# A change to a kernel

A Trainium2 kernel in raw Bass. Each change is traced through the code before it is run; then its result is given, and at the end why.

## The inputs

From the reference program:

~~~python
D_MODEL = 1024
BATCH = 1
SEQ = 256
DEPTH = 2
HEAD_DIM = 64
ROPE_DIM = HEAD_DIM // 4
ROPE_THETA = 500000.0
N_FOX_HEADS = 8
N_DSA_HEADS = 8
N_MOBA_HEADS = D_MODEL // HEAD_DIM
DSA_KV_RANK = 128
DSA_NOPE_DIM = HEAD_DIM - ROPE_DIM
DSA_V_DIM = HEAD_DIM
N_IDX_HEADS = 4
IDX_DIM = 64
DSA_TOPK_MAX = 256
MOBA_BLOCK = 256
MOBA_TOPB_MAX = 3
D_FF = 2816
CONV_WIDTH = 3
Q_BLOCK = 128
MOBA_Q_CHUNK = 16
EPS = 1e-6
N_EVEN = (DEPTH + 1) // 2
N_ODD = DEPTH // 2
FOX_WIDTH = N_FOX_HEADS * HEAD_DIM
DSA_WIDTH = N_DSA_HEADS * HEAD_DIM
EVEN_SIZES = (FOX_WIDTH, FOX_WIDTH, FOX_WIDTH, N_FOX_HEADS, DSA_WIDTH, DSA_KV_RANK, ROPE_DIM,
              N_IDX_HEADS * IDX_DIM, IDX_DIM, N_IDX_HEADS)
EVEN_IN_DIM = sum(EVEN_SIZES)
ODD_IN_DIM = 3 * N_MOBA_HEADS * HEAD_DIM
DEPTH_2 = 1
CHUNK = 64
QBLK = 128
P_DIM = 256
MLA_HEADS = 8
Q_LORA = 256
KV_LORA = 128
NOPE_D = 64
ROPE_D = 32
V_D = 64
ROPE_THETA_2 = 10000.0
ML_HEADS = 4
ML_HD = 128
ML_W = ML_HEADS * ML_HD
CONV_K = 4
def setup_inputs(seed=0):
    out = dict(first_inputs(seed))
    for name, value in second_inputs(seed + 1).items():
        if name != "x":
            out[name + "_2"] = value
    return out
def setup_inputs(seed=0):
    import zlib
    import numpy as np
    out = dict(_drawn_inputs(seed))
    spreads = {}
    factors = {'g_ckv': 4.686,
     'conv_b': 3.63,
     'q_norm_g_2': 3.416,
     'kv_norm_g_2': 2.883,
     'b_igate_2': 200.0,
     'b_router_group_2': 38.053,
     'b_router_expert_2': 15.023,
     'norm_ple_g_2': 68.219,
     'conv_b_2': 4.767,
     'mh_norm_g_2': 3.902,
     'ml_skip_2': 6.017,
     'norm_ffn_g_2': 3.465}
    for name, (base, spread) in spreads.items():
        noise = np.random.default_rng([zlib.crc32(name.encode()), seed]).standard_normal(out[name].shape)
        drawn = base * np.exp(spread * noise) if base else spread * noise
        out[name] = __import__('jax').numpy.asarray(drawn.astype(out[name].dtype))
    for name, factor in factors.items():
        out[name] = (out[name] * factor).astype(out[name].dtype)
    return out
~~~

## The kernel

This version passes the check below. Parts that the changes do not touch are left out, as marked.

~~~python
from contextlib import ExitStack
from itertools import chain, product
import numpy as np
import concourse.bass as bass
from concourse import mybir
ALU = mybir.AluOpType
ACT = mybir.ActivationFunctionType
F32 = mybir.dt.float32
F32R = mybir.dt.float32r
I32 = mybir.dt.int32
AX = mybir.AxisListType.X
P = 128
S = 256
DM = 1024
NEG = -1.0e30
LOW = -3.0e38
EPS = 1e-6
C_ID, C_U, C_ONE = 0, 128, 256
C_MA, C_MB = 384, 768
# ... lines 20 to 27 stand in the diff
def constants():
    c = np.zeros((P, C_W), np.float32)
    i = np.arange(P)
    c[:, C_ID:C_ID + P] = np.eye(P)
# ... lines 32 to 38 left out
    f = np.float32
    c[:, C_F1:C_F1 + 8] = f(500000.0) ** (-np.arange(0, 16, 2, dtype=f) / f(16))
# ... lines 41 to 47 stand in the diff
        self.sem, self.n = sem, 0
    def inc(self, ins):
        self.n += 1
        ins.then_inc(self.sem, 1)
        return self.n
    def hold(self, q):
        if self.n:
            q.wait_ge(self.sem, self.n)
# ... lines 56 to 58 left out
    def wait_ge(self, sem, value):
        if self.seen.get(sem.name, 0) < value:
            self.seen[sem.name] = value
            self.e.wait_ge(sem, value)
class Count:
    def __init__(self, sem):
        self.sem, self.n, self.at = sem, 0, {}
    def inc(self, ins, *name):
        self.n += 1
        self.at[name] = self.n
        ins.then_inc(self.sem, 1)
def build(nc, A, out):
    with ExitStack() as ctx:
        def sb(name, shape, dt=F32):
            return ctx.enter_context(nc.sbuf_tensor(name, shape, dt))
        def sem(name):
            return ctx.enter_context(nc.semaphore(name))
        bank = [ctx.enter_context(nc.psum_tensor(f"ps{i}", [P, 512], F32)) for i in range(8)]
        full = [sem(f"full{i}") for i in range(8)]
        drained = [sem(f"drained{i}") for i in range(8)]
        ring = sb("ring", [P, NU, UW])
        loaded = [sem(f"loaded{i}") for i in range(NU + NX)]
# ... lines 81 to 83 left out
        cst = sb("cst", [P, C_W])
# ... lines 85 to 102 left out
        rin = sb("rin", [P, 16])
# ... lines 104 to 112 left out
        at2 = sb("rt2", [P, 2, 256])
# ... lines 114 to 120 left out
        def opened(*shapes):
            room = ExitStack()
            stages[0] += 1
            return [room] + [room.enter_context(nc.sbuf_tensor(f"{n}_{stages[0]}", sh, dt)) for n, sh, dt in shapes]
        HH = (("hh", [P, 8, S], F32R), ("hl", [P, 8, S], F32R))
        QK = (("qT", [P, 8, S], F32), ("kT", [P, 8, S], F32))
        MH = (("mh", [P, 8, S], F32R), ("ml", [P, 8, S], F32R))
        W2 = (("wh", [P, 3, 1024], F32R), ("wl", [P, 3, 1024], F32R))
        PR = (("smb", [P, 3, 384], F32), ("pb", [P, 3, 384], F32), ("ptb", [P, 3, 384], F32))
        BIG = ("big", [P, 2, 3072], F32)
        SA = ("sA", [P, 2, 2048], F32)
        MBS = ("mb", [P, 2112], F32)
        wroom, wh, wl = opened(*W2)
        r1, big1, sA1, mb1, smb1, pb1, ptb1, tops = opened(BIG, SA, MBS, *PR, ("top", [P, 768], F32))
# ... lines 135 to 139 left out
        FF = (("ffh", [P, 22, S], F32R), ("ffl", [P, 22, S], F32R), ("ft", [P, 2, S], F32), ("gq", [P, 2, S], F32),
              ("low", [P, 4, S], F32))
        r1, hxf, ffh, ffl, ft, gq, low = opened(("hx", [P, 8, 2, S], F32R), *FF)
        r1.close()
        hhf, hlf = hxf[:, :, 0, :], hxf[:, :, 1, :]
        r1, big2, sA2, smb2, pb2, ptb2, qT2, kT2 = opened(BIG, ("sA", [P, 2, 1024], F32), *PR, *QK)
# ... lines 146 to 150 left out
        r1, big3, sA3, mb3, smb3, pb3, ptb3 = opened(("big", [P, 6656], F32), SA, MBS, *PR)
        r2, hh3, hl3 = opened(*HH)
        r2.close()
        r2, mh3, ml3 = opened(*MH)
        r2.close()
        r1.close()
# ... lines 157 to 167 stand in the diff
            ("gfl", [P, DM], F32), ("gap0", [P, DM], F32), ("gw2", [P, 2, 1024], F32R), ("gw3", [P, 10, 1024], F32R), *HH,
            ("sg", [P, 2, 1024], F32), ("gap1", [P, DM], F32), ("gw0", [P, 4, 1024], F32R))
        r1.close()
# ... lines 171 to 173 left out
        slot = [ring[:, i, :] for i in range(NU)] + [ringx[:, i, :] for i in range(NX)]
        units, chunks = [], []
# ... lines 176 to 227 left out
        u_um = unit("um", *[((lambda v, j=j: v[:, j * 512:(j + 1) * 512].rearrange("p (h e) -> p h e", h=4)),
                             A[n][0].rearrange("h d e -> d h e")) for j, n in enumerate(("w_mq_2", "w_mk_2", "w_mv_2"))])
        c_outm = split_of(rows_of(A["w_o_2"][0], 8), 1024)
        u_ple = unit("ple", (lambda v: v.rearrange("p (k n) -> p k n", k=2),
# ... lines 232 to 247 stand in the diff
        before = {}
        order = list(range(NU))
        for u, (_, parts) in enumerate(units):
# ... lines 251 to 260 left out
        def unit_in(q, u):
            k, v = place[u]
            q.wait_ge(loaded[k], v)
# ... lines 264 to 284 left out
        s_hm, s_mlo, s_mlh, s_mls = sem("hm_ready"), sem("mlo_ready"), sem("mlo_hi"), sem("mlo_split")
        s_hsb, s_hma = sem("hm_scale"), sem("hm_ready_act")
# ... lines 287 to 292 stand in the diff
        later, col = [], {}
        def small(dst, src):
            later.append((dst, src))
        def rows(name, tile, at, ap2d):
# ... lines 297 to 303 left out
        at = rows("fn0", 0, 8, rw(A["ffn_norm"][0]))
        at = rows("an1", 0, at, rw(A["attn_norm"][1]))
        at = rows("fn1", 0, at, rw(A["ffn_norm"][1]))
        at = rows("nm2", 0, at, rw(A["norm_mix_g_2"][0]))
        at = rows("fnl", 0, at, rw(A["final_norm"]))
        at = rows("nf2", 0, at, rw(A["norm_ffn_g_2"][0]))
        at = rows("np2", 0, at, rw(A["norm_ple_g_2"][0]))
        at = rows("qn2", 0, at, rw(A["q_norm_g_2"][0]))
        at = rows("kvn2", 0, at, rw(A["kv_norm_g_2"][0]))
        at = rows("cw2", 0, at, A["conv_w_2"][0].rearrange("k (r c) -> (k r) c", c=P))
        at = rows("cb2", 0, at, rw(A["conv_b_2"][0]))
        at = rows("mh2", 0, at, rw(A["mh_norm_g_2"][0]))
        NC0 = rows("sk2", 0, at, rw(A["ml_skip_2"][0]))
        for l in range(2):
            at = rows(f"cw{l}", 1 + l, 0, A["conv_w"][l].rearrange("k (r c) -> (k r) c", c=P))
# ... lines 319 to 337 left out
        turns, use = [0] * 8, {}
        rot = [0]
        def filled(q, *name):
            b, n = use[name]
            q.wait_ge(full[b], n + 1)
            return bank[b]
        def emptied(q, *name):
            b, n = use[name]
            q.wait_ge(drained[b], n + 1)
        def of(sems, *name):
            return sems[use[name][0]]
# ... lines 349 to 384 left out
        mxl, nm, den, deni = (v[:, :, 8:12] for v in (mxb, nbb, rs, rsi))
# ... lines 386 to 399 left out
        xhk, xlk = (v.rearrange("q t (k p) -> q t p k", p=P) for v in (xh, xl))
        xk = x[:, :, :].rearrange("q t (p k) -> q t p k", k=8)
        ur = cvr[:, :, :].rearrange("p a b -> p (a b)")[:, 0:288].rearrange("p (k n) -> p k n", k=8)
# ... lines 403 to 421 stand in the diff
        hsplit = {"an0": 0, "fn0": 8, "an1": 16, "fn1": 24, "nm2": 32, "np2": 40}
        rcol = {"an0": 0, "fn0": 2, "an1": 4, "fn1": 6, "mid": 8, "nm2": 10, "nf2": 12, "np2": 14}
        def rinv_of(name, t):
            return rin[:, rcol[name] + t:rcol[name] + t + 1]
        head_at = {h if h < 8 else h + 2: h for h in range(16)}
        G = {"fox": range(0, 8), "dsa": range(8, 16), "moba0": range(16, 24), "moba1": range(24, 32)}
# ... lines 428 to 435 left out
        def tensor(e):
# ... lines 437 to 446 left out
            def take(*name):
                rot[0] += 1
                return claim(rotation[rot[0] % len(rotation)], *name)
            def mm(o, l, r, start, stop):
                return e.matmul(o, l, r, start=start, stop=stop)
# ... lines 452 to 490 left out
            def tok_steps(name, norm, c0, width, hh, hl, h2, l2, banks2, fresh=False):
                for c in range(4):
                    wh_, wl_ = weights(c0 + c, h2, l2, 2)
                    if fresh and c == 0:
                        b2 = [claim(banks2[t], name, t) for t in range(2)]
# ... lines 496 to 646 left out
            def score_pair(name, qf, kf):
                def f(h):
                    hs = (h, h + 1)
                    b2 = [take("s", G[name][g]) for g in hs]
# ... lines 651 to 994 left out
            def score_ml(h):
                b, b2 = take("sd", h), claim(1, "s", G["ml"][h])
# ... lines 997 to 1000 left out
                mm(b2[:, P:384], mq[:, h, P:S], mk[:, h, :], True, True).then_inc(of(full, "s", G["ml"][h]), 1)
# ... lines 1002 to 1093 left out
            mm(b[:, 64:96], cst[:, C_ONE:C_ONE + P], msk[:, 1, :], False, True).then_inc(of(full, "rank"), 1)
            embed(1, 1)
            unit_done[u_ple] = (of(full, "ple", 1, 1), use["ple", 1, 1][1] + 1)
            def gather(g, part):
                if part == 0:
                    q.wait_ge(s_sel, g + 1)
                for m in range(2 * part, 2 * part + 2):
# ... lines 1101 to 1108 stand in the diff
                for j in range(4):
                    i, t = 2 * g + j // 2, j % 2
                    w = tr(b[:, j * P:(j + 1) * P], slots_of(i, t).bitcast(F32))
# ... lines 1112 to 1144 stand in the diff
                emptied(q, "gu", i)
                for m in range(2):
                    w = tr(b[:, m * P:(m + 1) * P], fa[:, i % 2, m * P:(m + 1) * P])
# ... lines 1148 to 1166 stand in the diff
                for n in range(2):
                    emptied(q, "dn", i, n)
                    for t in range(2):
# ... lines 1170 to 1196 stand in the diff
                tk = slice(t * P, (t + 1) * P)
                for n in range(2):
# ... lines 1199 to 1209 left out
        def scalar(e):
            q = Waits(e)
            hi = [0]
            def act(o, i, f, **kw):
                return e.activation(o, i, f, **kw)
            def copy(o, i):
                return e.activation(o, i, ACT.Copy)
            def split_hi(upto, h2):
                while hi[0] < upto:
                    c = hi[0]
                    u, half, n, _ = chunks[c]
                    src = unit_in(q, u)[:, half * n:(half + 1) * n]
                    if c >= 3:
                        q.wait_ge(*chunk_done[c - 3])
                    copy(h2[:, c % 3, 0:n], src).then_inc(w_hi, 1)
                    hi[0] += 1
            def evac(o, *name, rows=P, cols=512):
                b = filled(q, *name)
                copy(o, b[0:rows, 0:cols]).then_inc(of(drained, *name), 1)
# ... lines 1229 to 1263 left out
            def mix_hi(name, n, hi_):
                b = filled(q, name, n)
                copy(hi_, b[:, :]).then_inc(s_mhi, 1)
# ... lines 1267 to 1270 left out
            def evac_P(g, ptb):
# ... lines 1272 to 1274 left out
                copy(ptb[:, g % 3, :], b[:, 0:384]).then_inc(of(drained, "pt", g), 1)
            def logsig(r, a):
                q.wait_ge(s_lgd, 2 * r + 1)
                act(a, a, ACT.Exp).then_inc(s_lga, 1)
# ... lines 1279 to 1289 left out
            def side0():
# ... lines 1291 to 1293 left out
                act(lg[:, :, 0:8], lg[:, :, 0:8], ACT.Exp).then_inc(s_lga, 1)
# ... lines 1295 to 1405 left out
            def ffn(l):
# ... lines 1407 to 1426 left out
                def split(s):
# ... lines 1428 to 1498 left out
            def side2():
# ... lines 1500 to 1511 left out
                copy(kT3[64:96, :, :], b[64:96, 0:S].unsqueeze(1).to_broadcast([32, 8, S])).then_inc(of(drained, "krT2"), 1)
# ... lines 1513 to 1547 left out
            for h in range(4):
                b = filled(q, "mqk", h)
                copy(mq[:, h, :], b[:, 0:S])
                act(mk[:, h, :], b[:, S:2 * S], ACT.Copy, scale=float(128.0 ** -0.5)).then_inc(of(drained, "mqk", h), 1)
# ... lines 1552 to 1555 left out
            for i in range(15):
                if 2 <= i < 14:
                    evac_P(32 + i - 2, ptb3)
                if i < 12:
# ... lines 1560 to 1563 left out
                    else:
                        q.wait_ge(s_nb, g + 1)
                        act(smb3[:, g % 3, 0:P], smb3[:, g % 3, 0:P], ACT.Exp, bias=nm[:, 0, h:h + 1])
                        act(smb3[:, g % 3, P:384], smb3[:, g % 3, P:384], ACT.Exp, bias=nm[:, 1, h:h + 1]).then_inc(s_mlw, 1)
                        if h == 3:
                            act(em, nm, ACT.Exp).then_inc(s_em, 1)
# ... lines 1570 to 1573 left out
                if i == 11:
                    filled(q, "ml", 0)
                    b = filled(q, "ml", 1)
                    copy(mix[:, 1, 512:1024], b[:, :]).then_inc(of(drained, "ml", 1), 1)
# ... lines 1578 to 1601 left out
            for g in range(2):
                q.wait_ge(s_mlo, g + 1)
                copy(bank_of(mh3, 2 + g), mlo[:, g * 512:(g + 1) * 512]).then_inc(s_mlh, 1)
# ... lines 1605 to 1607 left out
            for n in range(2):
                emptied(q, (2, "out"), 0, n)
                copy(xhk[:, 0, 64 * n:64 * n + 64], xk[:, 0, 64 * n:64 * n + 64]).then_inc(s_xhi, 1)
            q.wait_ge(s_cl, CLATE)
            norm_T("nf2", hT)
            act(xg[:, 0, 0:4, :].rearrange("p k s -> p (k s)"), x[:, 0, :], ACT.Square, accum_out=st[:, 0:1]).then_inc(s_sq, 1)
            q.wait_ge(s_var, RV["nf2"])
            act(st[:, 16:18], st[:, 8:10], ACT.Sqrt).then_inc(s_std, 1)
            copy(xhk[:, 1], xk[:, 1]).then_inc(s_xhi, 1)
# ... lines 1617 to 1620 left out
            def gather(g, part):
# ... lines 1622 to 1627 left out
                w.then_inc(of(drained, "xg", g, m), 1)
            def slot_rows(g):
                if g % 2:
                    if g >= 2:
                        q.wait_ge(s_ys, 2 * g - 2)
                    evac(ScT[:, 2 * (g % 2):2 * (g % 2) + 2, :].rearrange("p a s -> p (a s)"), "ScT", g)
# ... lines 1634 to 1640 stand in the diff
            for t, n in ((0, 0), (0, 1), (1, 0)):
# ... lines 1642 to 1651 stand in the diff
                if i >= 2:
# ... lines 1653 to 1669 stand in the diff
                    b = filled(q, "dn", i, n)
                    if i >= 2:
                        q.wait_ge(s_ys, i - 1)
                    act(ysh[:, i % 2, n * 512:(n + 1) * 512], b[:, :], ACT.Copy, scale=wsl[:, i:i + 1]).then_inc(s_yh, 1)
# ... lines 1674 to 1701 left out
        def vector(e):
# ... lines 1703 to 1705 left out
            def tt(o, a, b, op):
                own.hold(q)
                return e.tensor_tensor(o, a, b, op)
            def ts(o, i, s1, s2, o1, o2=None):
                own.hold(q)
                if o2 is None:
                    return e.tensor_scalar(o, i, s1, None, o1)
                return e.tensor_scalar(o, i, s1, s2, o1, o2)
            def stt(o, a, s, b, o1, o2):
                own.hold(q)
                return e.scalar_tensor_tensor(out=o, in0=a, scalar=s, in1=b, op0=o1, op1=o2)
# ... lines 1717 to 1719 left out
            def cp(o, i):
                own.hold(q)
                return e.tensor_copy(o, i)
            def red(o, i, op):
                own.hold(q)
                return e.tensor_reduce(o, i, AX, op)
            def rcp(o, i):
                own.hold(q)
                return e.reciprocal(o, i)
            def evac(o, *name, rows=P, cols=512):
                b = filled(q, *name)
                cp(o, b[0:rows, 0:cols]).then_inc(of(drained, *name), 1)
            def split_lo(upto, h2, l2):
                while lo[0] < upto:
# ... lines 1734 to 1736 left out
                    tt(l2[:, c % 3, 0:n], slot[place[u][0]][:, half * n:(half + 1) * n], h2[:, c % 3, 0:n].bitcast(F32),
                       ALU.subtract).then_inc(w_split, 1)
                    lo[0] += 1
            def rinv(name, n, width, o):
                ts(st[:, 8:8 + n], st[:, 0:n], 1.0 / width, EPS, ALU.mult, ALU.add).then_inc(s_var, 1)
                q.wait_ge(s_std, RV[name])
                rcp(o, st[:, 16:16 + n]).then_inc(s_rstd, 1)
                q.wait_ge(s_rstd, RV[name])
            def norm_T(name, hh, hl=None, c0=None, h2=None, l2=None):
                if hl is not None:
                    split_lo(c0 + 1, h2, l2)
                for i in range(4):
# ... lines 1749 to 1751 left out
                    for j in range(2):
                        k = 2 * i + j
                        src = b[:, j * S:(j + 1) * S]
# ... lines 1755 to 1938 left out
            def top64(t):
                o0, kw = (0, P) if t == 0 else (P, S)
                s_, w_ = sc[:, o0:o0 + kw], wkb[:, o0:o0 + kw]
                src = s_
                for rnd in range(8):
# ... lines 1944 to 1948 left out
                    src = w_
# ... lines 1950 to 2030 left out
            def ffn(l):
# ... lines 2032 to 2063 left out
                def split(s):
# ... lines 2065 to 2194 left out
            cp(Ft, b[:, 0:8].rearrange("p (t h) -> p t h", t=2)).then_inc(of(drained, "cum2"), 1)
            q.wait_ge(s_lf, 2)
            tt(ab[:, :, :, 3:4], ig.unsqueeze(3), ab[:, :, :, 0:1], ALU.subtract).then_inc(s_ab, 1)
# ... lines 2198 to 2203 left out
            def ml_1(h, g):
# ... lines 2205 to 2213 left out
                ts(nm[:, :, h:h + 1], mxl[:, :, h:h + 1], -1.0, None, ALU.mult).then_inc(s_nb, 1)
# ... lines 2215 to 2222 left out
            def hm_steps():
                b = filled(q, "ml", 0)
                filled(q, "ml", 1)
                cp(hm[:, 0], b[:, :].rearrange("p (h d) -> p h d", d=P)).then_inc(of(drained, "ml", 0), 1)
# ... lines 2227 to 2248 left out
                rcp(st[:, 24:32], st[:, 16:24]).then_inc(s_rstd, 1)
                q.wait_ge(s_rstd, RV["mln"])
                own.inc(tt(hsc, st[:, 24:32].rearrange("p (t h) -> p t h", t=2), deni, ALU.mult))
                stt(hbi, bnm, -0.5, hsc, ALU.mult, ALU.mult).then_inc(s_hsb, 1)
# ... lines 2253 to 2304 left out
            for g in range(2):
                q.wait_ge(s_mlh, g + 1)
                tt(ml3[:, 4 + 2 * g:6 + 2 * g, :].rearrange("p k s -> p (k s)"), mlo[:, g * 512:(g + 1) * 512],
                   mh3[:, 4 + 2 * g:6 + 2 * g, :].rearrange("p k s -> p (k s)").bitcast(F32), ALU.subtract).then_inc(s_mls, 1)
# ... lines 2309 to 2315 stand in the diff
            def x_lo(t, h):
                q.wait_ge(s_xhi, 2 + t)
# ... lines 2318 to 2325 stand in the diff
            q.wait_ge(s_std, RV["nf2"])
            rcp(rin[:, 12:14], st[:, 16:18]).then_inc(s_rstd, 1)
# ... lines 2328 to 2330 left out
            for t in range(2):
                w = stt(rl_[:, t, 0:36], b[:, 36 * t:36 * t + 36], rinv_of("nf2", t), brt[:, :], ALU.mult, ALU.add)
            w.then_inc(of(drained, "route"), 1)
# ... lines 2334 to 2339 stand in the diff
            own.inc(tt(goh, goh, bc(mt, 4), ALU.not_equal))
            own.inc(ts(goh, goh, -1.0e30, None, ALU.mult))
            own.inc(tt(ing.rearrange("p t (g e) -> p t g e", e=8), rl5[:, :, 0:4, :],
                       goh.unsqueeze(3).to_broadcast([P, 2, 4, 8]), ALU.add))
# ... lines 2344 to 2351 left out
            own.inc(cp(i2, i8[:, :, 0:2]))
            io32 = cst[:, C_IO:C_IO + 32].unsqueeze(1).to_broadcast([P, 2, 32])
# ... lines 2354 to 2385 stand in the diff
                tt(gate_w[c][1], slot[place[u][0]][:, half * n:(half + 1) * n], gate_w[c][0].bitcast(F32),
                   ALU.subtract).then_inc(w_split, 1)
            def gather(g, part):
                m = 2 * part
                b = filled(q, "xg", g, m)
                if g >= 2:
                    filled(q, "gu", 2 * g - 3)
# ... lines 2393 to 2445 stand in the diff
                    b = filled(q, "dn", i, n)
                    q.wait_ge(s_yh, 2 * i + n + 1)
                    stt(ysl[:, i % 2, c], b[:, :], wsl[:, i:i + 1], ysh[:, i % 2, c].bitcast(F32), ALU.mult,
                        ALU.subtract).then_inc(of(drained, "dn", i, n), 1)
# ... lines 2450 to 2475 left out
            def last(t, n, width):
                c = slice(n * 512, n * 512 + width)
                stt(xs[:, t, c], x[:, t, c], st[:, 24 + t:25 + t], gfl[:, c], ALU.mult, ALU.mult).then_inc(s_xn, 1)
# ... lines 2479 to 2494 left out
            def tt(o, a, b, op):
                own_p.hold(q)
                return e.tensor_tensor(o, a, b, op)
# ... lines 2498 to 2539 left out
        def sync(e):
            q = Waits(e)
# ... lines 2542 to 2553 stand in the diff
                    q.wait_ge(*unit_done[before[u]])
# ... lines 2555 to 2558 left out
                    q.wait_ge(s_mlo, 2)
# ... lines 2560 to 2573 stand in the diff
            od = out[0].rearrange("(t p) d -> p t d", p=P)
            for i, (t, n, width) in enumerate(((0, 0, DM), (1, 0, 512), (1, 512, 512))):
# ... lines 2576 to 2582 left out
        def ask(e, who):
            e.wait_ge(s_flag, 1)
# ... lines 2585 to 2685 left out
~~~

## The check

Each version is built for the chip and then run in the instruction-level simulator with its race detector on. The run must end, and the outputs must be finite and agree with the reference within bounds. A version can fail by a data race, a semaphore race, a deadlock, NaN or inf, wrong values, a read of memory that it has not written, or a refusal by the build. The simulator fills memory that was never written with NaN and refuses most reads of bytes that still belong to an earlier tile.

## Change 1, to the kernel above

~~~diff
--- before.py
+++ after.py
@@ -20,8 +20,9 @@
 C_F1, C_F2 = 1152, 1160
 C_DS = 1176
 C_IO = 1212
-C_W = 1276
-CAP = 64
+C_W = 1278
+NS = 4
+NE = 32
 NU = 7
 NX = 5
 UW = 2048
@@ -41,7 +42,7 @@
     c[:, C_F2:C_F2 + 16] = f(1.0) / (f(10000.0) ** (np.arange(0, 32, 2, dtype=f) / f(32)))
     c[:, C_DS:C_DS + 4] = 4.0 - np.arange(4)
     c[:, C_DS + 4:C_DS + 36] = 32.0 - np.arange(32)
-    c[:, C_IO:C_IO + 64] = np.arange(64)
+    c[:, C_IO:C_IO + 65] = np.arange(65)
     return c
 class Own:
     def __init__(self, sem):
@@ -157,11 +158,12 @@
         r1, _, mla_hi, mla_lo = opened(("gap", [P, 8704], F32), ("mla_hi", [P, 2, 512], F32R), ("mla_lo", [P, 2, 512], F32R))
         r1.close()
         wroom.close()
-        r1, S_, xg, ringx, ScT, ysh, ysl, xh, xl, smr, wsl, rsl, w6, wt6 = opened(
-            ("S_", [P, 2, 2, 512], F32R), ("xg", [P, 2, 8, S], F32), ("ringx", [P, NX, UW], F32), ("ScT", [P, 4, S], F32R),
+        r1, S_, _, xg, ringx, ScT, ysh, ysl, xh, xl, smr, wsl, rsl, w10, wt10 = opened(
+            ("S_", [P, 2, 2, S], F32R), ("gap", [P, 1024], F32), ("xg", [P, 2, 8, S], F32), ("ringx", [P, NX, UW], F32),
+            ("ScT", [P, 4, S], F32R),
             ("ysh", [P, 2, DM], F32R), ("ysl", [P, 2, DM], F32R), ("xh", [P, 2, DM], F32R), ("xl", [P, 2, DM], F32R),
             ("smb", [P, 3, 384], F32), ("wsl", [P, 16], F32), ("rsl", [P, 16], F32),
-            ("w6", [P, 2, 16, 6], F32R), ("wt6", [P, 2, 2, 6], F32))
+            ("w10", [P, 2, 10, 10], F32R), ("wt10", [P, 2, 2, 10], F32))
         hT = xg[:, 1, :, :]
         r1.close()
         r1, gfl, _, gw2, gw3, hhp, hlp, sg, _, gw0 = opened(
@@ -232,16 +234,21 @@
                              A["w_ple_2"][0].rearrange("(k p) n -> p k n", p=P)))
         u_moe = len(units)
         u_gu, u_dn = {}, {}
-        for i in range(16):
+        members = [range(2 * i, 2 * i + 2) for i in range(4)] + [range(8 + 4 * i, 12 + 4 * i) for i in range(6)]
+        def of_expert(name, at, view):
+            if at < NS:
+                return view(A[name][0, at])
+            return lambda r: view(A[name][0, bass.ds(r + NS, 1)][0])
+        for of_i in members:
             for c in range(2):
-                for e_ in (2 * i, 2 * i + 1):
+                for e_ in of_i:
                     u_gu[c, e_] = unit(("gu", c, e_), *[
                         ((lambda v, g=g: v[:, g * 1024:(g + 1) * 1024].rearrange("p (k n) -> p k n", k=4)),
-                         A[nm][0, e_].rearrange("(p k) n -> p k n", k=8)[:, 4 * c:4 * c + 4, :])
+                         of_expert(nm, e_, lambda w, c=c: w.rearrange("(p k) n -> p k n", k=8)[:, 4 * c:4 * c + 4, :]))
                         for g, nm in enumerate(("w_gate_e_2", "w_up_e_2"))])
-            for e_ in (2 * i, 2 * i + 1):
+            for e_ in of_i:
                 u_dn[e_] = unit(("dn", e_), (lambda v: v.rearrange("p (k n) -> p k n", k=2),
-                                             A["w_down_e_2"][0, e_].rearrange("(k p) n -> p k n", p=P)))
+                                             of_expert("w_down_e_2", e_, lambda w: w.rearrange("(k p) n -> p k n", p=P))))
         u_gate = len(units)
         c_gate = [split_of(cols_of(A["w_ple_gate_2"][0], n * 512, 512), 1024) for n in range(2)]
         place, in_slot, landed = {}, [None] * (NU + NX), [0] * (NU + NX)
@@ -287,6 +294,7 @@
         s_cv2, s_sz, s_gsz = sem("conv2_first"), sem("z_silu"), sem("z_gain")
         s_xhi, s_xlo, s_smi, s_sme = (sem("moe_x_hi"), sem("moe_x_lo"), sem("softmax_in"), sem("softmax_exp"))
         s_msk, s_wt, s_sel, s_flag = sem("top2"), sem("moe_w"), sem("selected"), sem("flag_ready")
+        s_sort = sem("experts_sorted")
         s_wsl, s_msil, s_yh, s_ys = sem("slot_w"), sem("moe_silu"), sem("y_hi"), sem("y_scattered")
         s_sg, s_sgm = sem("gate_sig"), sem("gate_mul")
         own_d, own_a, own_p = Own(sem("dve_own")), Own(sem("act_own")), Own(sem("pool_own"))
@@ -403,19 +411,21 @@
         scr = smr[:, :, :].rearrange("p a b -> p (a b)")
         def v2d(o, n):
             return scr[:, o:o + 2 * n].rearrange("p (t n) -> p t n", t=2)
-        rl_, pr_ = v2d(0, 40), v2d(832, 40)
-        rl5, pr5 = (v.rearrange("p t (g e) -> p t g e", e=8) for v in (rl_, pr_))
-        ing, m8, i8, i2 = v2d(912, 32), v2d(976, 8), v2d(992, 8).bitcast(mybir.dt.uint32), v2d(1008, 2)
-        m5 = scr[:, 720:730].rearrange("p (t g) -> p t g", t=2)
-        ep, gp, goh = pr_[:, :, 0:32], pr_[:, :, 32:36], v2d(96, 4)
-        oh1, oh2, wt = v2d(192, 32), v2d(256, 32), v2d(320, 32)
-        msk, key, wres, sel = v2d(656, 32), v2d(412, 32), v2d(480, 32), v2d(548, 32)
-        m1, mg, mt = (scr[:, a:a + 2] for a in (400, 402, 408))
-        tot = scr[:, 616:648]
-        w3 = scr[:, 736:832].rearrange("p (t i c) -> p t i c", t=2, c=3)
-        flag = scr[:, 650:651].bitcast(I32)
+        rl_ = v2d(0, 40)
+        rl5 = rl_.rearrange("p t (g e) -> p t g e", e=8)
+        goh, oh1, oh2, wt, ing, msk, key, wres, sel = (v2d(o, n) for o, n in (
+            (80, 4), (88, 32), (152, 32), (216, 32), (280, 32), (344, 32), (408, 32), (472, 32), (536, 32)))
+        m8, i8, i2, i24 = v2d(600, 8), v2d(616, 8).bitcast(mybir.dt.uint32), v2d(632, 2), v2d(636, 2)
+        es = v2d(640, 5)
+        k12, w12, mt = v2d(650, 2), v2d(654, 2), scr[:, 658:660]
+        tot, over, flag = scr[:, 660:661], scr[:, 661:664], scr[:, 664:665].bitcast(I32)
+        cnt, cnt2, thr = scr[:, 666:698], scr[:, 698:726], scr[:, 726:758]
+        top32, perm = scr[:, 758:790], scr[:, 790:822]
+        ids = scr[:, 822:854].bitcast(mybir.dt.uint32)
+        pa, pb_, keyp = v2d(854, 28), v2d(910, 28), v2d(966, 28)
+        w3 = scr[:, 1022:1122].rearrange("p (t i c) -> p t i c", t=2, c=5)
         def slots_of(i, t):
-            return S_[:, (i // 4) % 2, t, (i % 4) * P:(i % 4 + 1) * P]
+            return S_[:, (i // 2) % 2, t, (i % 2) * P:(i % 2 + 1) * P]
         chunk_done, unit_done, head_done = {}, {}, {}
         RV = {n: i + 1 for i, n in enumerate(("an0", "ckn", "fn0", "an1", "fn1", "nm2", "cq", "mln", "nf2", "np2", "fin0", "fin1"))}
         SQ = {"an0": 2, "fn0": 4, "an1": 6, "fn1": 8, "nm2": 11, "nf2": 12, "np2": 13, "fin0": 14}
@@ -1101,8 +1111,8 @@
                     b = take("xg", g, m)
                     for k in (2 * m, 2 * m + 1):
                         for n_, (v, t) in enumerate(((xh, 0), (xh, 1), (xl, 0), (xl, 1))):
-                            o_ = S_[:, (g // 2) % 2, t, (g % 2) * S:(g % 2 + 1) * S]
-                            w = mm(b[:, (k % 2) * S:(k % 2 + 1) * S], v[:, t, k * P:(k + 1) * P], o_, n_ == 0, n_ == 3)
+                            w = mm(b[:, (k % 2) * S:(k % 2 + 1) * S], v[:, t, k * P:(k + 1) * P], S_[:, g % 2, t, :],
+                                   n_ == 0, n_ == 3)
                     w.then_inc(of(full, "xg", g, m), 1)
             def slot_rows(g):
                 b, b2 = take("ScT", g), take("wsl", g)
@@ -1112,33 +1122,34 @@
                 w.then_inc(of(full, "ScT", g), 1)
                 if g == 0:
                     q.wait_ge(s_wt, 1)
+                if g == 1:
+                    q.wait_ge(s_wt, 2)
                 for j in range(2):
                     i = 2 * g + j
                     for t in range(2):
-                        w = mm(b2[:, 6 * j:6 * j + 6], slots_of(i, t), w6[:, t, i, :], t == 0, t == 1)
+                        w = mm(b2[:, 10 * j:10 * j + 10], slots_of(i, t), w10[:, t, i, :], t == 0, t == 1)
                 w.then_inc(of(full, "wsl", g), 1)
             def gate_up(i):
-                b = take("gu", i)
+                b, n = take("gu", i), P // len(members[i])
                 for k in range(8):
                     if i == 0 and k == 4:
                         slot_rows(0)
                     if k % 2 == 0:
                         emptied(q, "xg", i // 2, k // 2)
-                    for h, e_ in enumerate((2 * i, 2 * i + 1)):
+                    for h, e_ in enumerate(members[i]):
                         u = u_gu[k // 4, e_]
                         if k % 4 == 0:
                             unit_in(q, u)
-                        c0 = (i % 2) * P + 64 * h
-                        w = mm(b[64 * h:64 * h + 64, :].rearrange("p (g n) -> p g n", g=2), xg[:, (i // 2) % 2, k, c0:c0 + 64],
+                        c0 = (i % 2) * P + n * h
+                        w = mm(b[n * h:n * h + n, :].rearrange("p (g n) -> p g n", g=2), xg[:, (i // 2) % 2, k, c0:c0 + n],
                                slot[place[u][0]].rearrange("p (g k n) -> p k g n", g=2, k=4)[:, k % 4], k == 0, k == 7)
-                        if k == 3:
-                            gu.inc(w, i, h)
-                            unit_done[u] = (gu.sem, gu.n)
-                        if k == 7 and h == 0:
-                            gu.inc(w, i, h, 1)
-                            unit_done[u] = (gu.sem, gu.n)
+                    if k == 3:
+                        gu.inc(w, i)
+                        for e_ in members[i]:
+                            unit_done[u_gu[0, e_]] = (gu.sem, gu.n)
                 w.then_inc(of(full, "gu", i), 1)
-                unit_done[u] = (of(full, "gu", i), use["gu", i][1] + 1)
+                for e_ in members[i]:
+                    unit_done[u_gu[1, e_]] = (of(full, "gu", i), use["gu", i][1] + 1)
             gu = Count(sem("gate_up_used"))
             def act_T(i):
                 b = take("aT", i)
@@ -1148,19 +1159,20 @@
                 w.then_inc(of(full, "aT", i), 1)
             def down(i):
                 emptied(q, "aT", i)
+                r = P // len(members[i])
                 for n in range(2):
                     b = take("dn", i, n)
                     for m in range(2):
-                        for h in range(2):
-                            u = u_dn[2 * i + h]
+                        for h, e_ in enumerate(members[i]):
+                            u = u_dn[e_]
                             if n == 0 and m == 0:
                                 unit_in(q, u)
                             vd = slot[place[u][0]].rearrange("p (k n) -> p k n", k=2)
-                            w = mm(b[h * 64:h * 64 + 64, :], at2[:, i % 2, m * P + h * 64:m * P + h * 64 + 64],
+                            w = mm(b[h * r:h * r + r, :], at2[:, i % 2, m * P + h * r:m * P + h * r + r],
                                    vd[:, m, n * 512:(n + 1) * 512], m == 0, m == 1)
                     w.then_inc(of(full, "dn", i, n), 1)
-                for h in range(2):
-                    unit_done[u_dn[2 * i + h]] = (of(full, "dn", i, 1), use["dn", i, 1][1] + 1)
+                for e_ in members[i]:
+                    unit_done[u_dn[e_]] = (of(full, "dn", i, 1), use["dn", i, 1][1] + 1)
             ysc = Count(s_ys)
             def scatter(i):
                 emptied(q, "ScT", i // 2)
@@ -1170,27 +1182,27 @@
                         b = claim(2 * t + n, "moe", t, n) if i == 0 else bank[2 * t + n]
                         for v in (ysh, ysl):
                             w = mm(b[:, :], ScT[:, i % 4, t * P:(t + 1) * P], v[:, i % 2, n * 512:(n + 1) * 512],
-                                   i == 0 and v is ysh, i == 15 and v is ysl)
-                        if i == 15:
+                                   i == 0 and v is ysh, i == 9 and v is ysl)
+                        if i == 9:
                             w.then_inc(of(full, "moe", t, n), 1)
-                if i < 15:
+                if i < 9:
                     ysc.inc(w, i)
             for part in range(2):
                 q.wait_ge(s_xlo, 3 + part)
                 gather(0, part)
-            for i in range(16):
+            for i in range(10):
                 gate_up(i)
-                if i == 12:
+                if i == 7:
                     ask(e, "PE")
-                if i < 14:
+                if i < 8:
                     gather(i // 2 + 1, i % 2)
-                if i < 14 and i % 2:
+                if i < 8 and i % 2:
                     slot_rows(i // 2 + 1)
                 act_T(i)
                 if i >= 1:
                     scatter(i - 1)
                 down(i)
-            scatter(15)
+            scatter(9)
             general(e, "PE")
             norm_T("np2", added("moe"))
             for t in range(2):
@@ -1634,7 +1646,7 @@
                 b = filled(q, "wsl", g)
                 if g >= 2:
                     q.wait_ge(s_wsl, g - 1)
-                copy(wt6[:, g % 2, :, :].rearrange("p j c -> p (j c)"), b[:, 0:12]).then_inc(of(drained, "wsl", g), 1)
+                copy(wt10[:, g % 2, :, :].rearrange("p j c -> p (j c)"), b[:, 0:20]).then_inc(of(drained, "wsl", g), 1)
             def gate_hi(c):
                 u, half, n, _ = chunks[c_gate[0] + c]
                 copy(gate_w[c][0], unit_in(q, u)[:, half * n:(half + 1) * n]).then_inc(w_hi, 1)
@@ -1642,10 +1654,10 @@
                 evac(ple[:, t, n * 512:(n + 1) * 512], "ple", t, n)
             evac(ple[:, 1, 512:1024], "ple", 1, 1)
             q.wait_ge(s_smi, 1)
-            act(scr[:, 832:912], scr[:, 832:912], ACT.Exp).then_inc(s_sme, 1)
+            act(scr[:, 640:650], scr[:, 640:650], ACT.Exp).then_inc(s_sme, 1)
             for part in range(2):
                 gather(0, part)
-            for i in range(16):
+            for i in range(10):
                 if i == 0:
                     slot_rows(0)
                 b = filled(q, "gu", i)
@@ -1653,17 +1665,17 @@
                     emptied(q, "gu", i - 2)
                 q.wait_ge(s_wsl, i // 2 + 1)
                 act(fs[:, i % 2, :], b[:, 0:S], ACT.Silu, scale=rsl[:, i:i + 1]).then_inc(s_msil, 1)
-                if i < 14:
+                if i < 8:
                     gather(i // 2 + 1, i % 2)
-                if i < 14 and i % 2:
+                if i < 8 and i % 2:
                     slot_rows(i // 2 + 1)
                 b = filled(q, "aT", i)
                 if i >= 2:
                     filled(q, "dn", i - 2, 1)
                 copy(at2[:, i % 2, :], b[:, 0:S]).then_inc(of(drained, "aT", i), 1)
-                if i == 12:
+                if i == 7:
                     ask(e, "ACT")
-                if i == 15:
+                if i == 9:
                     for c in range(3):
                         gate_hi(c)
                 for n in range(2):
@@ -2309,7 +2321,7 @@
                 split_lo(c_outm + 6 + g, wh, wl)
             split_lo(c_outm + 8, wh, wl)
             add_x((2, "out"))
-            own.inc(e.memset(rl_[:, :, 36:40], -1.0e30))
+            own.inc(e.memset(w3, 0.0))
             norm_T("nf2", hT)
             def bc(v, n):
                 return v.unsqueeze(2).to_broadcast([P, 2, n])
@@ -2318,8 +2330,6 @@
                 ks = slice(4 * h * P, 4 * (h + 1) * P)
                 tt(xl[:, t, ks].rearrange("q (k p) -> q p k", p=P), xk[:, t, :, 4 * h:4 * h + 4],
                    xh[:, t, ks].rearrange("q (k p) -> q p k", p=P).bitcast(F32), ALU.subtract).then_inc(s_xlo, 1)
-            def pairs(v):
-                return v.rearrange("p t (i c) -> p t i c", c=2)
             q.wait_ge(s_sq, SQ["nf2"])
             ts(st[:, 8:10], st[:, 0:2], 1.0 / DM, EPS, ALU.mult, ALU.add).then_inc(s_var, 1)
             x_lo(0, 0)
@@ -2334,6 +2344,7 @@
             emptied(q, "route")
             lgr = rl_[:, :, 32:36]
             own.inc(red(mt, lgr, ALU.max))
+            tt(es[:, :, 0:4], lgr, bc(mt, 4), ALU.subtract)
             own.inc(tt(goh, lgr, bc(mt, 4), ALU.is_equal))
             own.inc(tt(goh, goh, cst[:, C_DS:C_DS + 4].unsqueeze(1).to_broadcast([P, 2, 4]), ALU.mult))
             own.inc(red(mt, goh, ALU.max))
@@ -2354,32 +2365,56 @@
             tt(oh1, io32, bc(i2[:, :, 0], 32), ALU.is_equal)
             own.inc(tt(oh2, io32, bc(i2[:, :, 1], 32), ALU.is_equal))
             tt(msk, oh1, oh2, ALU.add).then_inc(s_msk, 1)
+            tt(es[:, :, 4:5], m8[:, :, 1:2], m8[:, :, 0:1], ALU.subtract).then_inc(s_smi, 1)
             x_lo(1, 0)
             b = filled(q, "rank")
             own.inc(tt(key, b[:, 0:64].rearrange("p (t n) -> p t n", t=2), msk, ALU.mult))
-            own.inc(ts(key, key, -1.0, None, ALU.add))
             def slot_rows(g):
                 if g % 2 == 0:
                     if g >= 2:
                         q.wait_ge(s_ys, 2 * g - 2)
                     evac(ScT[:, 0:2, :].rearrange("p a s -> p (a s)"), "ScT", g)
                 emptied(q, "wsl", g)
-                v = wt6[:, g % 2, :, :]
-                own.inc(tt(rsl[:, 2 * g:2 * g + 2], v[:, :, 2], v[:, :, 5], ALU.add))
-                for h in range(2):
-                    w = tt(wsl[64 * h:64 * h + 64, 2 * g:2 * g + 2], v[64 * h:64 * h + 64, :, h], v[64 * h:64 * h + 64, :, 3 + h],
-                           ALU.add)
-                    if h == 0:
-                        own.inc(w)
+                v, r = wt10[:, g % 2, :, :], P // len(members[2 * g])
+                own.inc(tt(rsl[:, 2 * g:2 * g + 2], v[:, :, 4], v[:, :, 9], ALU.add))
+                for h in range(len(members[2 * g])):
+                    w = tt(wsl[r * h:r * h + r, 2 * g:2 * g + 2], v[r * h:r * h + r, :, h], v[r * h:r * h + r, :, 5 + h], ALU.add)
                 w.then_inc(s_wsl, 1)
-            def select(n, h):
-                if n >= 2 and h == 0:
-                    filled(q, "wsl", 2 * n - 3)
+            def select(g):
+                if g >= 2:
+                    filled(q, "wsl", g - 2)
+                n = len(members[2 * g]) * 2
+                of_g = key[:, :, 0:4] if g == 0 else keyp[:, :, members[2 * g][0] - NS:members[2 * g][0] - NS + n]
                 for t in range(2):
-                    w = tt(S_[:, n % 2, t, h * S:(h + 1) * S].rearrange("p (e c) -> p e c", c=64),
-                           cst[:, C_IO:C_IO + 64].unsqueeze(1).to_broadcast([P, 4, 64]),
-                           key[:, t, 8 * n + 4 * h:8 * n + 4 * h + 4].unsqueeze(2).to_broadcast([P, 4, 64]), ALU.is_equal)
+                    w = tt(S_[:, g % 2, t, :].rearrange("p (e c) -> p e c", e=n),
+                           cst[:, C_IO + 1:C_IO + 1 + S // n].unsqueeze(1).to_broadcast([P, n, S // n]),
+                           of_g[:, t, :].unsqueeze(2).to_broadcast([P, n, S // n]), ALU.is_equal)
                 w.then_inc(s_sel, 1)
+            def sort(rnd):
+                o, n = slice(8 * rnd, 8 * rnd + 8), 8 if rnd < 3 else 4
+                src = cnt[:, NS:NE] if rnd == 0 else cnt2
+                if rnd:
+                    own.hold(q)
+                    own.inc(e.match_replace(cnt2, top32[:, 8 * rnd - 8:8 * rnd], cnt[:, NS:NE] if rnd == 1 else cnt2, LOW))
+                own.hold(q)
+                own.inc(e.max(top32[:, o], src))
+                own.hold(q)
+                e.max_index(ids[:, o], top32[:, o], src).then_inc(s_sort, 1)
+                q.wait_ge(s_sort, rnd + 1)
+            def of_both(o, a, z, v, split=False):
+                for t in range(2):
+                    for w, k in ((pa, 0), (pb_, 1)):
+                        ts(w[:, t, a:z], perm[:, a:z], i24[:, t, k:k + 1], v[:, t, k:k + 1], ALU.is_equal,
+                           ALU.mult).then_inc(own.sem, 1)
+                        own.n += 1
+                x_, y_ = pa[:, :, a:z], pb_[:, :, a:z]
+                if split:
+                    x_, y_ = (w.rearrange("p t (i c) -> p t i c", c=o.shape[3]) for w in (x_, y_))
+                return tt(o, x_, y_, ALU.add)
+            def two_parts(i0, i1):
+                g = w10[:, :, i0:i1, :]
+                own.inc(cp(g[:, :, :, 0:5], w3[:, :, i0:i1, :]))
+                tt(g[:, :, :, 5:10], w3[:, :, i0:i1, :], g[:, :, :, 0:5].bitcast(F32), ALU.subtract).then_inc(s_wt, 1)
             def gate_lo(c):
                 u, half, n, _ = chunks[c_gate[0] + c]
                 q.wait_ge(w_hi, c_gate[0] + c + 1)
@@ -2393,53 +2428,69 @@
                 for k in (2 * m, 2 * m + 1):
                     w = ts(xg[:, g % 2, k, :], b[:, (k % 2) * S:(k % 2 + 1) * S], gnf[:, k:k + 1], None, ALU.mult)
                 w.then_inc(of(drained, "xg", g, m), 1)
-            select(0, 0)
+            select(0)
             x_lo(1, 1)
-            own.inc(red(m5, rl5, ALU.max))
-            tt(pr5, rl5, m5.unsqueeze(3).to_broadcast([P, 2, 5, 8]), ALU.subtract).then_inc(s_smi, 1)
+            b = filled(q, "rank")
+            own.inc(stt(cnt, b[:, 64:96], 32.0, cst[:, C_DS + 4:C_DS + 36], ALU.mult, ALU.add))
+            red(tot, b[:, 64:64 + NS], ALU.max).then_inc(of(drained, "rank"), 1)
+            sort(0)
             gather(0, 0)
-            b = filled(q, "rank")
-            red(tot[:, 0:1], b[:, 64:96], ALU.max).then_inc(of(drained, "rank"), 1)
-            emptied(q, "rank")
-            ts(flag, tot[:, 0:1], CAP + 0.5, None, ALU.is_gt).then_inc(s_flag, 1)
-            own.inc(cp(w3[:, :, :, 2], rin[:, 12:14].unsqueeze(2).to_broadcast([P, 2, 16])))
-            select(0, 1)
+            tt(sel, oh1, key, ALU.mult)
+            own.inc(tt(wres, oh2, key, ALU.mult))
+            red(k12[:, :, 0], sel, ALU.add)
+            own.inc(red(k12[:, :, 1], wres, ALU.add))
             gather(0, 1)
             q.wait_ge(s_sme, 1)
-            own.inc(red(m5, pr5, ALU.add))
-            own.inc(rcp(m5, m5))
-            own.inc(tt(pr5, pr5, m5.unsqueeze(3).to_broadcast([P, 2, 5, 8]), ALU.mult))
-            own.inc(red(mg, gp, ALU.max))
-            own.inc(tt(wt, msk, ep, ALU.mult))
-            own.inc(red(m1, wt, ALU.add))
-            own.inc(rcp(m1, m1))
-            own.inc(tt(m1, m1, mg, ALU.mult))
-            own.inc(tt(wt, wt, bc(m1, 32), ALU.mult))
-            own.inc(ts(sel, key, CAP - 0.5, None, ALU.is_gt))
+            red(mt, es[:, :, 0:4], ALU.add)
+            ts(i24, i2, -float(NS), None, ALU.add)
+            cp(perm[:, 0:4], ids[:, 0:4])
+            own.inc(ts(w12[:, :, 0], es[:, :, 4], 1.0, None, ALU.add))
+            own.inc(tt(w12[:, :, 0], w12[:, :, 0], mt, ALU.mult))
+            own.inc(rcp(w12[:, :, 0], w12[:, :, 0]))
+            own.inc(tt(w12[:, :, 1], w12[:, :, 0], es[:, :, 4], ALU.mult))
+            tt(sel, oh1, bc(w12[:, :, 0], 32), ALU.mult)
+            own.inc(tt(wres, oh2, bc(w12[:, :, 1], 32), ALU.mult))
+            tt(wt, sel, wres, ALU.add)
+            own.inc(cp(w3[:, :, :, 4], rin[:, 12:14].unsqueeze(2).to_broadcast([P, 2, 10])))
+            own.inc(cp(w3[:, :, 0:2, 0:2], wt[:, :, 0:4].rearrange("p t (i c) -> p t i c", c=2)))
+            two_parts(0, 2)
+            own.inc(of_both(keyp[:, :, 0:4], 0, 4, k12))
+            select(1)
+            own.inc(of_both(w3[:, :, 2:4, 0:2], 0, 4, w12, True))
+            slot_rows(0)
+            for rnd in range(1, 4):
+                sort(rnd)
+            own.inc(cp(perm[:, 4:28], ids[:, 4:28]))
+            own.inc(of_both(keyp[:, :, 4:28], 4, 28, k12))
+            own.inc(of_both(w3[:, :, 4:10, 0:4], 4, 28, w12, True))
+            two_parts(2, 10)
+            ts(over[:, 1:2], top32[:, 0:1], -2079.5, None, ALU.add)
+            ts(over[:, 2:3], top32[:, 4:5], -1055.5, None, ALU.add)
+            ts(over[:, 0:1], tot, -64.5, None, ALU.add)
+            own.inc(tt(thr, cnt, top32[:, 3:4].to_broadcast([P, 32]), ALU.is_ge))
+            own.inc(red(tot, over, ALU.max))
+            own.inc(ts(thr, thr, 32.0, 32.5, ALU.mult, ALU.add))
+            own.inc(e.memset(thr[:, 0:NS], 64.5))
+            own.inc(tt(sel, key, thr.unsqueeze(1).to_broadcast([P, 2, 32]), ALU.is_gt))
             own.inc(tt(wres, wt, sel, ALU.mult))
-            own.inc(tt(w3[:, :, :, 0:2], pairs(wt), pairs(wres), ALU.subtract))
-            own.inc(cp(w6[:, :, :, 0:3], w3))
-            tt(w6[:, :, :, 3:6], w3, w6[:, :, :, 0:3].bitcast(F32), ALU.subtract).then_inc(s_wt, 1)
-            for i in range(16):
-                if i == 0:
-                    slot_rows(0)
+            ts(flag, tot, 0.0, None, ALU.is_gt).then_inc(s_flag, 1)
+            for i in range(10):
                 b = filled(q, "gu", i)
                 if i >= 2:
                     filled(q, "aT", i - 2)
                 q.wait_ge(s_msil, i + 1)
                 stt(fa[:, i % 2, :], b[:, S:2 * S], rsl[:, i:i + 1], fs[:, i % 2, :], ALU.mult,
                     ALU.mult).then_inc(of(drained, "gu", i), 1)
-                if i == 12:
+                if i == 7:
                     ask(e, "DVE")
-                if i == 15:
+                if i == 9:
                     for c in range(3):
                         gate_lo(c)
-                if i % 4 == 1 and i < 12:
-                    for h in range(2):
-                        select(i // 4 + 1, h)
-                if i < 14:
+                if i % 2 and i < 6:
+                    select((i + 3) // 2)
+                if i < 8:
                     gather(i // 2 + 1, i % 2)
-                if i < 14 and i % 2:
+                if i < 8 and i % 2:
                     slot_rows(i // 2 + 1)
                 for n in range(2):
                     c = slice(n * 512, (n + 1) * 512)
@@ -2542,12 +2593,18 @@
             e.dma_start(x[:, 0, :], A["x"][0, 0:P, :]).then_inc(s_x0, 16)
             e.dma_start(cst[:, 0:C_MA], A["const"][:, 0:C_MA]).then_inc(s_c0, 16)
             last_chunk = {u: c for c, (u, _, _, final) in enumerate(chunks) if final}
-            for u, (_, parts) in enumerate(units):
+            found = {}
+            for u, (name, parts) in enumerate(units):
                 if u == u_moe:
                     emptied(q, "cv", 2)
                     for o, n, name in ((32, 4, "group"), (0, 32, "expert")):
                         e.dma_start(ur[:, :, o:o + n], A[f"w_router_{name}_2"][0].rearrange("(k p) n -> p k n", p=P)).then_inc(s_ur, 16)
                 k = place[u][0]
+                e_ = name[-1] if name and name[0] in ("gu", "dn") else 0
+                if e_ >= NS:
+                    q.wait_ge(s_sort, (e_ - NS) // 8 + 1)
+                    if e_ not in found:
+                        found[e_] = e.value_load(ids[0:1, e_ - NS:e_ - NS + 1], min_val=0, max_val=NE - NS - 1)
                 if before[u] in last_chunk:
                     q.wait_ge(w_split, last_chunk[before[u]] + 1)
                 elif before[u] is not None:
@@ -2560,14 +2617,14 @@
                 elif k >= NU:
                     filled(q, "mla", 1)
                 for view, src in parts:
-                    e.dma_start(view(slot[k]), src).then_inc(loaded[k], 16)
+                    e.dma_start(view(slot[k]), src(found[e_]) if e_ >= NS else src).then_inc(loaded[k], 16)
                 if u == 1:
                     for dst, src in later[:n_early]:
                         e.dma_start(dst, src).then_inc(s_c, 16)
                 if u == NU - 1:
                     for dst, src in later[n_early:]:
                         e.dma_start(dst, src).then_inc(s_cl, 16)
-            filled(q, "wsl", 5)
+            filled(q, "wsl", 4)
             e.dma_start(gfl[:, :], A["final_norm_g_2"].partition_broadcast(P)).then_inc(s_gf, 16)
             ask(e, "SP")
             general(e, "SP")
~~~

### Trace

1. The hunks, in order.
 - Constants: `C_W` 1276→1278, `NS = 4`, `NE = 32`, iota lengthened to 65.
 - Room: `S_` halved plus a 4 KiB gap; `w10`/`wt10` replace `w6`/`wt6`.
 - Units: `members`, 10 groups; experts at position 4 and up are addressed by a runtime value.
 - `s_sort`, and a new layout of `scr`.
 - PE: `gather`, `slot_rows`, `gate_up`, `down`, `scatter` for 10 groups.
 - ACT: `wt10` copy, `Exp` over 640:650, loop of 10.
 - DVE: memset of `w3`, `es`, `sort`, `of_both`, `two_parts`, `select`, the overflow test.
 - SP: `value_load`, `wsl` 4 before `gfl`.

2. Scratch layout. `rl_` 0–80, `goh` 80–88, nine views end at `sel` 536–600, `m8` 600–616, `i8` –632, `i2` –636, `i24` –640, `es` 640–650, `k12` –654, `w12` –658, `mt` –660, `tot` 660, `over` 661–664, `flag` 664, `cnt` 666–698, `cnt2` –726, `thr` –758, `top32` –790, `perm` –822, `ids` –854, `pa` –910, `pb_` –966, `keyp` –1022, `w3` –1122. The tile holds 3·384 = 1152 floats, and nothing overlaps. The iota ends at 1212+65 = 1277, inside `C_W`.

3. Room. `S_` 4096 B plus gap 4096 B equals the former 8192 B, so later tiles keep their offsets. `w10` is 800 B against 768 and `wt10` 160 against 96: 96 B more. `gfl` now covers all of `S_`. Its last reader is `slot_rows(4)`, whose last matmul raises `full` for `("wsl", 4)`, and SP has `filled(q, "wsl", 4)`. Ordered.

4. Does `gw2` now hit live data? It lies at 8192–16384, which is `xg[:, 0]`. Group 9 reads `xg[:, (9//2) % 2]`, also half 0; formerly group 15 read half 1. ACT writes the gate tiles at `if i == 9:` after `b = filled(q, "aT", i)`. PE issues `act_T(9)` after `gate_up(9)`, and matmuls complete in program order (the Trainium skill, TensorE page). So all reads of `xg[:, 0]` are over.

5. Units. Four groups of 6 plus six of 12 give 24+72 = 96, the former 16·6. The ring therefore has the same unit count before the gate. A four-member group needs four units at once, within 12 slots. `unit_done` for the first half comes at k = 3 from the last h, which follows the other members on PE.

6. Matmul shapes. For i = 0, n = 64, h = 0,1; for i = 4, n = 32, outputs at partitions 0, 32, 64, 96; i = 9 likewise. Open accumulation groups share a bank, but in different quadrants. The PSUM page of the Trainium skill states that such groups are independent. `down` uses r the same way. Legal.

7. Semaphores of selection. DVE `select(0)` makes `s_sel` 1, `select(1)` 2, then i = 1, 3, 5 call `select(2)`, `(3)`, `(4)`. PE wants 3 at `gather(2, 0)` after `gate_up(2)`, 4 after `gate_up(4)`, 5 after `gate_up(6)`. `select(2)` overwrites half 0 after `filled(q, "wsl", 0)`, the last read of that half. Same for 3 with `wsl` 1 and 4 with `wsl` 2.

8. First-trip cycle? PE in `gate_up(0)` at k = 4 enters `slot_rows(0)` and waits `s_wt` 1. DVE reaches `two_parts(0, 2)` after both `gather(0, ...)` calls and `s_sme`, which need nothing from `gate_up(0)`. Then `select(1)`, then `slot_rows(0)` waits for PE. PE's k = 0..3 use experts 0 and 1, whose addresses are static, so SP does not need `s_sort`. Sorts 1 to 3 and the second `s_wt` come before the DVE loop; PE needs `s_wt` 2 in `slot_rows(1)` after `gate_up(1)`, whose experts 2 and 3 are static too. No cycle.

9. `ScT`: `slot_rows(4)` waits `s_ys` 6 before overwriting rows of scatters 4 and 5. PE has issued `scatter(5)` at i = 6, before `slot_rows(4)` at i = 7. Closes. `i < 9` gives nine increments; the greatest wait in the loops is i−1 = 8.

10. Sort. `cnt = 32·count + 32 − e` makes distinct values. Round 0 reads 28 values; rounds 1 to 3 replace the prior eight. Round 3 leaves four real entries, and only `ids` 0 to 27 are read. `max_index` raises `s_sort` and DVE waits for it, so the next `match_replace` does not meet a running read. SP waits (e_−4)//8+1: 4→1, 11→1, 12→2, 31→4. Loaded values stay in 0..27, so `r + NS` stays under 32. The inner `for o, n, name` overwrites `name` only at `u_moe`, which is expert 0; `"expert"` gives e_ = 0. Harmless.

11. Registers: 28 loaded values are kept in `found`. The Trainium skill does not say how many SP has; the printed lines show no refusal. Nor are the names of FFN units printed, which the `("gu", "dn")` test also sees.

12. Values. `key` keeps 0 for unselected experts and is compared with 1..64, so none match. Weights are 1/((1+e)·Σ) and that times e: the same normalised top-two softmax. `es` is written by DVE; the second write carries `s_smi`, ACT's `Exp` covers exactly 640:650, DVE waits `s_sme`. `w3` is zeroed first, so columns 2 and 3 of groups 0..3 are 0; column 4 takes `rin`. Both `two_parts` calls fill all of `w10`. `of_both` with o.shape[3] = 2 then 4 splits 4→2×2 and 24→6×4.

13. Overflow. 64 tokens give at most 2048+28 = 2076 < 2079.5; 65 give at least 2081. 32 give at most 1052 < 1055.5; 33 at least 1057. `thr` is 64.5 for the four largest and for experts 0..3, else 32.5. Consistent with the slots.

14. Held operands. Plain ops hold on the own semaphore. `sel`, `mt`, `i24`, `k12` are each followed by an own increment before being read. The exception is `own.inc(e.memset(thr[:, 0:NS], 64.5))`, with no hold after `ts(thr, thr, ...)`. Does it race? It reads nothing; both are writes by the VectorE, which is strict FIFO, and the VectorE page measures stale reads only for a read after a write. The Trainium skill does not state write-after-write there. The later `tt(sel, key, thr...)` holds after both. This stays a small doubt, not a shown failure.

15. `wsl` writes lost their intermediate own increment; they go to separate partitions, both inputs start in one quadrant, and readers wait `s_wsl` or `s_yh`. Nothing is left open.

16. Weighing. The riskiest new accesses are the runtime-addressed loads, closed by `q.wait_ge(s_sort, (e_ - NS) // 8 + 1)`, and the unheld memset. Neither yields a shown fault; register capacity and the detector's view of the memset are the remaining risks. The forecast is that the version should pass.

Verdict before the run: it passes the check (chance of passing: 69 in 100).

### Result

The version failed with a data race.

~~~text
RaceCondition: Single-core race (core 0)
WRITE(smb_13) without proper synchronization with prior op WRITE(smb_13) which is DVE instruction #1246, but this WRITE is only synchronized with DVE instructions through #1245.
Prior Instruction I-11324 : DVE TensorScalarPtr wait:S[dve_own]>=329 out=[dt.float32@smb_13_set+726:[[1152, 128], [1, 32]]] in=[dt.float32@smb_13_set+726:[[1152, 128], [1, 32]], 32, 32.5] op0=AluOpType.mult reverse0=False op1=AluOpType.add reverse1=False apply_transpose=False is_tensor_scalar_addr=False is_scalar_tensor_tensor=False is_tensor_tensor_scan=False negate_second_output=False  update:S[dve_own]++1
Current Instruction I-11325 : DVE Memset out=[dt.float32@smb_13_set+726:[[1152, 128], [1, 4]]] mode=Const constant=1115750400  update:S[dve_own]++1
~~~

## Trying a fix

Step 14 named this pair: DVE instruction #1246 writes 32 words at smb_13+726, `thr`, and I-11325, the 64.5 memset, rewrites four of them, synchronized only through #1245. The repair must wait for #1246's `dve_own` increment before the memset, keeping both writes.

~~~diff
--- before.py
+++ after.py
@@ -2471,4 +2471,5 @@
             own.inc(red(tot, over, ALU.max))
             own.inc(ts(thr, thr, 32.0, 32.5, ALU.mult, ALU.add))
+            own.hold(q)
             own.inc(e.memset(thr[:, 0:NS], 64.5))
             own.inc(tt(sel, key, thr.unsqueeze(1).to_broadcast([P, 2, 32]), ALU.is_gt))
~~~

The hold waits for the increment of the multiply-add, already issued on the same queue, so it closes the overlap and cannot deadlock. The other new raw calls hold already, except the memset of `w3`, which comes earlier in DVE order and was not reported. No count or space changes. What remains is a fault hidden behind this one: the runtime-addressed loads, the four-member groups or the left-out general path. The printed waits and slots close, so passing is more likely. Chance of passing: 77 in 100.

The patched version passed the check.

The run confirms that the wait was the missing order; the patched version was not run on a chip. The patch cures the fault: the memset of `thr` now follows the completed multiply-add. It gives up only the overlap of those two writes and keeps the whole change. The unheld `own.inc(e.memset(w3, 0.0))` stays as it was and drew no report in this run.

## Why change 1 failed

The deciding rule comes from the message: the checker requires synchronization even between two overlapping writes by VectorE instructions. Before the change no `thr` existed: `sel` came from one comparison of `key` with `CAP - 0.5`, so no pair of overlapping writes stood here.

Harm to a chip is unclear and not run. The Trainium skill's VectorE page says the DRAIN is not a data-visibility fence, and the stale cases measured there are reads after writes.

The trace in hindsight. Step 14 reached the right pair and let it go. It took strict FIFO and the lack of a measured write-after-write hazard as enough to call it "a small doubt". FIFO order on a queue gives issue order, not completion of the first write.

The printed code showed the answer: `tt`, `ts`, `stt`, `cp`, `red` and `rcp` each begin with `own.hold(q)`, `sort` adds one by hand before each direct call, and `Own.inc` contains no wait.

Step 14 was also wrong to call this memset the exception among unheld operations: `own.inc(e.memset(w3, 0.0))` is unheld too, and the patched version keeps that line unchanged. The closing words of step 15, "Nothing is left open", were false, since this pair was open. Step 16 then listed the pair as a remaining risk yet forecast a pass. The arithmetic in steps 3, 5, 9 and 13 recounts correctly.

To carry over. Where helpers insert the same-engine wait, check each direct engine call in a change for overlap with every earlier write of that engine that no wait or explicit drain covers yet, not only the one just before it: a wrapper that only increments orders nothing earlier, and this checker rejects two overlapping VectorE writes when no wait or explicit drain before the second covers the first.
